# A change to a kernel

A Trainium2 kernel in Tile. Each change is traced through the code before it is run; then its result is given, and at the end why.

## The reference

~~~python
import math
import jax, jax.numpy as jnp
from jax import lax
import numpy as np
D_MODEL = 1024
BATCH = 1
SEQ = 512
DEPTH = 2
DEC_BATCH = 8
DEC_SEQ = 4
PAST_LEN = 4096
PAGE_SIZE = 128
N_RET_HEADS = 4
HD_QK = 128
HD_V = 256
D_RET_QK = N_RET_HEADS * HD_QK
D_RET_V = N_RET_HEADS * HD_V
D_CONV = 1024
CONV_W = 3
D_FF = 2816
CHUNK = 128
ROPE_BASE = 10000.0
NORM_EPS = 1e-6
N_NORMS = 6
IN_SIZES = (D_RET_QK, D_RET_QK, D_RET_V, D_RET_V, D_CONV, D_CONV, D_CONV, 2 * D_MODEL)
N_IN = sum(IN_SIZES)
kernel_name = "retention_shortconv_gated_hybrid_step"
def rmsnorm(x, g):
    xf = x.astype(jnp.float32)
    y = xf * lax.rsqrt(jnp.mean(xf * xf, axis=-1, keepdims=True) + NORM_EPS)
    return (y * g.astype(jnp.float32)).astype(x.dtype)
def head_rmsnorm(x):
    xf = x.astype(jnp.float32)
    return (xf * lax.rsqrt(jnp.mean(xf * xf, axis=-1, keepdims=True) + NORM_EPS)).astype(x.dtype)
def swiglu(x, w_up, w_down):
    gate, up = jnp.split(x @ w_up, 2, axis=-1)
    return (jax.nn.silu(gate) * up) @ w_down
def rotary(x, pos):
    d = x.shape[-1]
    half = d // 2
    inv_freq = ROPE_BASE ** (-(jnp.arange(half, dtype=jnp.float32) * 2.0 / d))
    ang = pos.astype(jnp.float32)[:, None] * inv_freq[None, :]
    cos = jnp.cos(ang)[None, :, None, :]
    sin = jnp.sin(ang)[None, :, None, :]
    xf = x.astype(jnp.float32)
    x1, x2 = xf[..., :half], xf[..., half:]
    return jnp.concatenate([x1 * cos - x2 * sin, x2 * cos + x1 * sin], axis=-1).astype(x.dtype)
def log_gammas():
    gam = 1.0 - jnp.exp(jnp.linspace(math.log(1.0 / 32), math.log(1.0 / 512), N_RET_HEADS, dtype=jnp.float32))
    return jnp.log(gam)
def retention(q, k, v, s0):
    B, T, H, _ = q.shape
    C = math.gcd(T, CHUNK)
    n = T // C
    lg = log_gammas()
    idx = jnp.arange(C, dtype=jnp.float32)
    diff = idx[:, None] - idx[None, :]
    dmat = jnp.where(diff[None] >= 0, jnp.exp(jnp.maximum(diff, 0.0)[None] * lg[:, None, None]), 0.0)
    xi = jnp.exp((idx[:, None] + 1.0) * lg[None, :])[None, :, :, None]
    zeta = jnp.exp((C - 1.0 - idx)[:, None] * lg[None, :])[None, :, :, None]
    g_chunk = jnp.exp(C * lg)[None, :, None, None]
    def to_chunks(t):
        return t.astype(jnp.float32).reshape(B, n, C, H, t.shape[-1]).transpose(1, 0, 2, 3, 4)
    def step(s, blk):
        qc, kc, vc = blk
        scores = jnp.einsum('bihd,bjhd->bhij', qc, kc) * dmat[None]
        inner = jnp.einsum('bhij,bjhe->bihe', scores, vc)
        cross = jnp.einsum('bihd,bhde->bihe', qc, s) * xi
        s_new = g_chunk * s + jnp.einsum('bjhd,bjhe->bhde', kc * zeta, vc)
        return s_new, inner + cross
    s_fin, o = lax.scan(step, s0.astype(jnp.float32), (to_chunks(q), to_chunks(k), to_chunks(v)))
    o = o.transpose(1, 0, 2, 3, 4).reshape(B, T, H, HD_V)
    return o.astype(v.dtype), s_fin.astype(s0.dtype)
def short_conv(a, buf, w):
    T = a.shape[1]
    full = jnp.concatenate([buf.astype(a.dtype), a], axis=1)
    z = sum(w[i] * full[:, i:i + T] for i in range(CONV_W))
    return z, full[:, -(CONV_W - 1):]
def mixer(u, pos, s0, buf0, w_in, conv_w, w_ret_out, w_conv_out, w_o):
    B, T, _ = u.shape
    proj = u @ w_in
    cuts = [int(c) for c in np.cumsum(IN_SIZES)[:-1]]
    q, k, v, g, bg, cg, xc, gates = jnp.split(proj, cuts, axis=-1)
    q = rotary(q.reshape(B, T, N_RET_HEADS, HD_QK), pos)
    k = rotary(k.reshape(B, T, N_RET_HEADS, HD_QK), pos) * (HD_QK ** -0.5)
    v = v.reshape(B, T, N_RET_HEADS, HD_V)
    o, s_new = retention(q, k, v, s0)
    o = head_rmsnorm(o).reshape(B, T, D_RET_V)
    o_ret = (jax.nn.silu(g) * o) @ w_ret_out
    z, buf_new = short_conv(cg * xc, buf0, conv_w)
    o_conv = (bg * z) @ w_conv_out
    gate_r, gate_c = jnp.split(jax.nn.sigmoid(gates), 2, axis=-1)
    merged = gate_r * o_ret + gate_c * o_conv
    return merged @ w_o, s_new, buf_new
def layer(x, pos, s0, buf0, norms, w_ffn1_up, w_ffn1_down, w_in, conv_w, w_ret_out, w_conv_out, w_o,
          w_ffn2_up, w_ffn2_down):
    h = x + 0.5 * rmsnorm(swiglu(rmsnorm(x, norms[0]), w_ffn1_up, w_ffn1_down), norms[1])
    m, s_new, buf_new = mixer(rmsnorm(h, norms[2]), pos, s0, buf0, w_in, conv_w, w_ret_out, w_conv_out, w_o)
    h = h + rmsnorm(m, norms[3])
    h = h + 0.5 * rmsnorm(swiglu(rmsnorm(h, norms[4]), w_ffn2_up, w_ffn2_down), norms[5])
    return h, s_new, buf_new
def setup_inputs(seed: int = 0) -> dict:
    key = jax.random.key(seed)
    ks = jax.random.split(key, 16)
    f32 = jnp.float32
    def nrm(k, shape, scale):
        return jax.random.normal(k, shape, f32) * scale
    return {
        "x_prompt": nrm(ks[0], (BATCH, SEQ, D_MODEL), 1.0),
        "x_sample": nrm(ks[1], (DEC_BATCH, DEC_SEQ, D_MODEL), 1.0),
        "state_ret": nrm(ks[2], (DEPTH, DEC_BATCH, N_RET_HEADS, HD_QK, HD_V), 1.0),
        "state_conv": nrm(ks[3], (DEPTH, DEC_BATCH, CONV_W - 1, D_CONV), 0.5),
        "norms": 1.0 + nrm(ks[4], (DEPTH, N_NORMS, D_MODEL), 0.05),
        "w_ffn1_up": nrm(ks[5], (DEPTH, D_MODEL, 2 * D_FF), D_MODEL ** -0.5),
        "w_ffn1_down": nrm(ks[6], (DEPTH, D_FF, D_MODEL), D_FF ** -0.5),
        "w_in": nrm(ks[7], (DEPTH, D_MODEL, N_IN), D_MODEL ** -0.5),
        "conv_w": nrm(ks[8], (DEPTH, CONV_W, D_CONV), CONV_W ** -0.5),
        "w_ret_out": nrm(ks[9], (DEPTH, D_RET_V, D_MODEL), D_RET_V ** -0.5),
        "w_conv_out": nrm(ks[10], (DEPTH, D_CONV, D_MODEL), D_CONV ** -0.5),
        "w_o": nrm(ks[11], (DEPTH, D_MODEL, D_MODEL), D_MODEL ** -0.5),
        "w_ffn2_up": nrm(ks[12], (DEPTH, D_MODEL, 2 * D_FF), D_MODEL ** -0.5),
        "w_ffn2_down": nrm(ks[13], (DEPTH, D_FF, D_MODEL), D_FF ** -0.5),
    }
def reference(x_prompt, x_sample, state_ret, state_conv, norms, w_ffn1_up, w_ffn1_down, w_in, conv_w,
              w_ret_out, w_conv_out, w_o, w_ffn2_up, w_ffn2_down):
    pos_p = jnp.arange(SEQ, dtype=jnp.int32)
    pos_s = PAST_LEN + jnp.arange(DEC_SEQ, dtype=jnp.int32)
    yp, ys = x_prompt, x_sample
    sp_list, bp_list, ss_list, bs_list = [], [], [], []
    for l in range(DEPTH):
        params = (norms[l], w_ffn1_up[l], w_ffn1_down[l], w_in[l], conv_w[l], w_ret_out[l], w_conv_out[l],
                  w_o[l], w_ffn2_up[l], w_ffn2_down[l])
        s0_p = jnp.zeros((BATCH, N_RET_HEADS, HD_QK, HD_V), x_prompt.dtype)
        b0_p = jnp.zeros((BATCH, CONV_W - 1, D_CONV), x_prompt.dtype)
        yp, sp, bp = layer(yp, pos_p, s0_p, b0_p, *params)
        ys, ss, bs = layer(ys, pos_s, state_ret[l], state_conv[l], *params)
        sp_list.append(sp); bp_list.append(bp); ss_list.append(ss); bs_list.append(bs)
    ret_state_prompt = jnp.stack(sp_list)
    conv_state_prompt = jnp.stack(bp_list)
    ret_state_sample = jnp.stack(ss_list)
    conv_state_sample = jnp.stack(bs_list)
    return (yp, ys, ret_state_prompt, conv_state_prompt, ret_state_sample, conv_state_sample)
_drawn_inputs = setup_inputs
def setup_inputs(seed=0):
    import zlib
    import numpy as np
    out = dict(_drawn_inputs(seed))
    spreads = {}
    factors = {}
    for name, (base, spread) in spreads.items():
        noise = np.random.default_rng([zlib.crc32(name.encode()), seed]).standard_normal(out[name].shape)
        drawn = base * np.exp(spread * noise) if base else spread * noise
        out[name] = __import__('jax').numpy.asarray(drawn.astype(out[name].dtype))
    for name, factor in factors.items():
        out[name] = (out[name] * factor).astype(out[name].dtype)
    return out
~~~

## The kernel

This version passes the check below. Parts that the changes do not touch are left out, as marked.

~~~python
import math
from contextlib import ExitStack
import numpy as np
import concourse.bass as bass
import concourse.tile as tile
from concourse import mybir
F32 = mybir.dt.float32
F32R = mybir.dt.float32r
AF = mybir.ActivationFunctionType
ALU = mybir.AluOpType
DM = 1024
SEQ = 512
DEPTH = 2
NB = 8
TS = 4
NS = NB * TS
NT = SEQ + NS
HALF = NT // 2
# ... lines 19 to 21 left out
DV = 256
DFF = 2816
P = 128
KT = DM // P
FT = DFF // P
PARTS = [(0, 8), (8, 15), (15, 22)]
# ... lines 28 to 42 stand in the diff
    return np.log(gam.astype(np.float64)).astype(np.float32)
def f32exp(x):
    return np.exp(x.astype(np.float32).astype(np.float64)).astype(np.float32)
def constant_table():
    c = np.zeros((P, C_END), np.float32)
    half = DQK // 2
# ... lines 49 to 52 left out
    c[:half, C_COS:C_COS + NT] = cos
    c[half:, C_COS:C_COS + NT] = cos
    c[:half, C_SIN:C_SIN + NT] = sin
    c[half:, C_SIN:C_SIN + NT] = -sin
    lg = log_gammas()
    idx = np.arange(P, dtype=np.float32)
    for h in range(NH):
        c[:, C_XI + h * P:C_XI + (h + 1) * P] = f32exp((idx + 1) * lg[h])[None, :]
        diff = idx[None, :] - idx[:, None]
        c[:, C_DM + h * P:C_DM + (h + 1) * P] = np.where(diff >= 0, f32exp(np.maximum(diff, 0) * lg[h]), 0)
        c[:, C_ZETA + h] = f32exp((P - 1 - idx) * lg[h])
        c[:, C_ZS + h * TS:C_ZS + (h + 1) * TS] = f32exp((TS - 1 - idx[:TS]) * lg[h])[None, :]
        row, col = np.arange(P) % NS, np.arange(NS)
        d = (col[None, :] % TS - row[:, None] % TS).astype(np.float32)
# ... lines 67 to 73 stand in the diff
    for b in range(NB):
        c[:, C_MB + b] = (np.arange(P) % NS) // TS == b
    c[:, C_NEG] = -((np.arange(P) // NS) % 2)
    return c
class Job:
    def __init__(self, w, mv, evac, before=None, after=None):
        self.w, self.mv, self.evac, self.before, self.after = w, mv, evac, before, after
class Trunk:
    def __init__(self, ctx, tc, a):
        self.tc, self.nc, self.a = tc, tc.nc, a
        self.cp = ctx.enter_context(tc.tile_pool(name="const", bufs=1))
        self.up = ctx.enter_context(tc.tile_pool(name="act", bufs=U_BUFS))
        self.tp = ctx.enter_context(tc.tile_pool(name="tmp", bufs=T_BUFS))
        self.wp = ctx.enter_context(tc.tile_pool(name="wts", bufs=1))
        self.pp = ctx.enter_context(tc.tile_pool(name="psum", bufs=1, space=bass.MemoryType.PSUM))
        self.uid = 0
        self.jobs = []
        self.n_loaded = self.n_prepped = 0
        self.raw, self.hl = {}, {}
        self.side = []
        self.clock = self.side_at = 0.0
    def name(self, s):
        self.uid += 1
        return f"{s}_{self.uid}"
    def u(self, s, dt=F32, shape=None):
        return self.up.tile(shape or [P, NT], dt, tag="u", name=self.name(s))
# ... lines 100 to 108 stand in the diff
        return slice(half * HALF, (half + 1) * HALF)
    def load(self, upto):
        while self.n_loaded < min(upto, len(self.jobs)):
            w = self.jobs[self.n_loaded].w
            n = w.shape[1]
            r = self.wp.tile([P, 1024], F32, tag="raw", bufs=RAW_BUFS, name=self.name("raw"))
# ... lines 115 to 121 stand in the diff
            r, n = self.raw.pop(i)
# ... lines 123 to 129 stand in the diff
    def mm(self, ps, w, x, start, stop):
        self.nc.tensor.matmul(out=ps[:, :HALF], lhsT=w, rhs=x, start=start, stop=stop)
    def step(self, i, k, nk, mv, banks):
        hi, lo = self.hl[i]
        ks = slice(k * P, (k + 1) * P)
        xh, xl = mv
        for half, ps in banks:
            self.mm(ps, hi[:, ks], xh[:, self.hs(half)], k == 0, False)
            self.mm(ps, hi[:, ks], xl[:, self.hs(half)], False, False)
        for half, ps in banks:
            self.mm(ps, lo[:, ks], xh[:, self.hs(half)], False, k == nk - 1)
        self.clock += 3 * len(banks) * 0.1157
    def run(self, i):
        j = self.jobs[i]
        self.prep(i + 1 + LOOK)
        if j.before:
            j.before()
        mv = j.mv()
        banks = [(0, self.ps()), (1, self.ps())]
        for k, m in enumerate(mv):
# ... lines 150 to 162 stand in the diff
            nc.scalar.activation(out=acc[:, self.hs(half)], in_=src, func=AF.Square)
            return
        q = self.t("sq")
        nc.scalar.activation(out=q, in_=src, func=AF.Square)
        a = acc[:, self.hs(half)]
        if f == KT - 1:
            nc.vector.scalar_tensor_tensor(out=a, in0=q, scalar=EPS * DM / P, in1=a, op0=ALU.add, op1=ALU.add)
        elif pool:
            nc.gpsimd.tensor_tensor(out=a, in0=a, in1=q, op=ALU.add)
        else:
            nc.vector.tensor_tensor(out=a, in0=a, in1=q, op=ALU.add)
# ... lines 174 to 180 stand in the diff
        nc.scalar.activation(out=q, in_=y, func=AF.Square)
        nc.vector.scalar_tensor_tensor(out=q, in0=ps[:, :HALF], scalar=-0.5 / d, in1=q, op0=ALU.mult, op1=ALU.mult)
        nc.vector.scalar_tensor_tensor(out=out[:, self.hs(half)], in0=q, scalar=1.5, in1=y, op0=ALU.add, op1=ALU.mult)
    def split(self, hi, lo, x, sl):
        self.nc.scalar.activation(out=hi[:, sl], in_=x[:, sl], func=AF.Copy)
# ... lines 186 to 196 stand in the diff
        up, down = a["w_up"], a["w_down"]
        jobs = []
        ph["y"] = {}
        for pi, (p0, p1) in enumerate(PARTS):
            hh = {}
            def pair(i, hh=hh):
                st = {}
                def mv():
                    return list(zip(ph["xh"], ph["xl"]))
# ... lines 206 to 222 stand in the diff
            def dn(m, pi=pi, p0=p0, p1=p1, hh=hh):
                last = pi == len(PARTS) - 1
                def mv():
                    return [hh[i] for i in range(p0, p1)]
                def ev(half, ps):
                    s = self.hs(half)
                    if pi == 0:
                        if half == 0:
                            ph["y"][m] = self.u("y")
                        nc.scalar.activation(out=ph["y"][m][:, s], in_=ps[:, :HALF], func=AF.Copy)
                    else:
                        y = ph["y"][m][:, s]
                        nc.vector.tensor_tensor(out=y, in0=ps[:, :HALF], in1=y, op=ALU.add)
                        if last:
                            self.y_stats(ph, m, half)
                return Job(down[l, n, m, :, p0 * P:p1 * P], mv, ev)
            jobs += [dn(m) for m in range(KT)]
        return jobs
    def y_stats(self, ph, m, half):
        if m == 0 and half == 0:
            ph["yacc"] = self.u("yacc")
        self.square_sum(ph["yacc"], half, ph["y"][m][:, self.hs(half)], m)
    def mix_jobs(self, ph):
        nc, a = self.nc, self.a
        l = ph["l"]
        w = a["w_in"]
        jobs = []
        ret, rhl, bz, bzhl, rm, mhl = {}, {}, {}, {}, {}, {}
        ph["y"] = {}
        ph["ret"] = ret
        def mv():
            return list(zip(ph["xh"], ph["xl"]))
        def rot(half, ps, dst, s):
            sl = self.hs(half)
            t = self.t("rot")
            d = dst[:, sl]
            cr, sr = ph["cosr"], ph["sinr"]
            nc.vector.scalar_tensor_tensor(out=d, in0=ps[:, :HALF], scalar=s, in1=cr[:, sl], op0=ALU.mult, op1=ALU.mult)
            for o, i in ((slice(64, 128), slice(0, 64)), (slice(0, 64), slice(64, 128))):
                nc.vector.scalar_tensor_tensor(out=t[o, :], in0=ps[i, :HALF], scalar=s, in1=sr[i, sl],
                                               op0=ALU.mult, op1=ALU.mult)
            nc.vector.tensor_tensor(out=d, in0=d, in1=t, op=ALU.add)
        def head(h):
            st = {"h": h, "v": {}, "sg": {}}
            def ev_q(half, ps):
                if half == 0:
                    st["q"] = self.u("q")
                rot(half, ps, st["q"], 1.0)
            def ev_k(half, ps):
                if half == 0:
                    st["k"] = self.u("k")
# ... lines 274 to 296 left out
        def conv(f):
            st = {}
            def ev_cg(half, ps):
                t = st[half] = self.t("cg")
                nc.vector.tensor_tensor(out=t, in0=ps[:, :HALF], in1=ph["r2"][:, self.hs(half)], op=ALU.mult)
            def ev_xc(half, ps):
                if half == 0:
                    A = st["A"] = self.u("A")
                    S = st["S"] = self.tp.tile([P, NB, 6], F32, tag="as", bufs=2, name=self.name("as"))
                    nc.gpsimd.memset(A[:, 0:2], 0.0)
                    nc.gpsimd.tensor_copy(S[:, :, 0:2], ph["sc"][:, f])
                A, S = st["A"], st["S"]
# ... lines 309 to 312 left out
                if half == 1:
# ... lines 314 to 317 left out
                    cw = [self.cw[:, (l * 3 + i) * KT + f:(l * 3 + i) * KT + f + 1] for i in range(3)]
# ... lines 319 to 327 left out
            def ev_bg(half, ps):
                s = self.hs(half)
                t = self.t("bg")
                nc.vector.tensor_tensor(out=t, in0=ps[:, :HALF], in1=ph["r"][:, s], op=ALU.mult)
                nc.vector.tensor_tensor(out=st["z"][:, s], in0=st["z"][:, s], in1=t, op=ALU.mult)
                if half == 1:
                    bz[f] = st["z"]
                    if f >= 3:
                        split_bz(f)
            return [Job(w[l, I_CG + f], mv, ev_cg), Job(w[l, I_XC + f], mv, ev_xc), Job(w[l, I_BG + f], mv, ev_bg)]
        def split_bz(f):
            bzhl[f] = (self.u("bh", F32R), self.u("bl", F32R))
            self.split(*bzhl[f], bz.pop(f), slice(0, NT))
        def split_ret(f):
            rhl[f] = (self.u("rh", F32R), self.u("rl", F32R))
            self.split(*rhl[f], ret.pop(f), slice(0, NT))
        def out_pair(m, wi, wo, hl, last):
            st = {}
            def ev_gate(half, ps):
                if half == 0:
                    st["g"] = self.u("gate")
                s = self.hs(half)
                g = st["g"][:, s]
                nc.vector.tensor_tensor(out=g, in0=ps[:, :HALF], in1=ph["r"][:, s], op=ALU.mult)
                nc.scalar.activation(out=g, in_=g, func=AF.Sigmoid)
            def ev_out(half, ps):
                s = self.hs(half)
                g = st["g"][:, s]
                nc.vector.tensor_tensor(out=g, in0=ps[:, :HALF], in1=g, op=ALU.mult)
# ... lines 357 to 367 stand in the diff
                split_ret(f)
# ... lines 369 to 374 stand in the diff
                    ph["y"][m] = self.u("y")
                nc.scalar.activation(out=ph["y"][m][:, self.hs(half)], in_=ps[:, :HALF], func=AF.Copy)
                self.y_stats(ph, m, half)
            return Job(a["w_o"][l, m], lambda: [mhl[f] for f in range(KT)], ev)
        def out_states():
# ... lines 380 to 387 stand in the diff
        jobs[first].before = ready_ret
        first = len(jobs)
        for f in range(3, KT):
            jobs += conv(f)
        jobs[first].before = ready_conv
# ... lines 393 to 403 stand in the diff
    def mix_tables(self, ph, half):
        nc, s = self.nc, self.hs(half)
# ... lines 406 to 412 stand in the diff
        q, k, v, sg = st["q"], st["k"], st["v"], st["sg"]
        ident = self.c(C_ID, P)
        gam4 = float(self.g_sample[h])
        gamc = float(self.g_chunk[h])
        S = slice(SEQ, NT)
# ... lines 418 to 420 left out
        def every_b(at):
            return self.c(at, TS).unsqueeze(1).to_broadcast([P, NB, TS])
        kz, qx = self.tp.tile([P, NS], F32, tag="s", bufs=4, name=self.name("kz")), None
        nc.vector.tensor_tensor(out=bj(kz), in0=bj(k[:, S]), in1=every_b(C_ZS + h * TS), op=ALU.mult)
# ... lines 425 to 428 left out
        nc.vector.tensor_tensor(out=k4[:, :, 1], in0=kb, in1=k4[:, :, 0].bitcast(F32), op=ALU.subtract)
        for e in range(2):
# ... lines 431 to 433 left out
            nc.vector.tensor_tensor(out=v4[:, 1], in0=vb, in1=v4[:, 0].bitcast(F32), op=ALU.subtract)
        kr = self.u("kr")
        nc.vector.tensor_copy(kr[:, 0:128].rearrange("p (i t) -> p i t", i=4), k[:, S].unsqueeze(1).to_broadcast([P, 4, NS]))
        qx = self.tp.tile([P, NS], F32, tag="s", bufs=4, name=self.name("qx"))
# ... lines 438 to 444 left out
        def split_state(g):
            hi, lo = d["hl", g] = self.u("s0h", F32R, [P, 2, DV]), self.u("s0l", F32R, [P, 2, DV])
# ... lines 447 to 450 left out
        def s_transposes():
# ... lines 452 to 464 left out
        def s_scores():
# ... lines 466 to 476 left out
        def s_group(g):
            px, py = self.misc(), self.misc()
            hi, lo = d.pop(("hl", g))
            n = 0
            for b in range(2):
                lhsT = self.qm[:, (2 * g + b) * P:(2 * g + b + 1) * P]
                for x in (hi, lo):
                    nc.tensor.matmul(out=px[:, :DV], lhsT=lhsT, rhs=x[:, b], start=n == 0, stop=n == 3 and g != 0)
                    n += 1
            if g == 0:
                nc.tensor.matmul(out=px[:, :DV], lhsT=self.l1, rhs=d["v4"][:, :DV], start=False, stop=True)
            for b in range(2):
                nc.tensor.matmul(out=py[:, b * DV:(b + 1) * DV], lhsT=d["kb", g // 2][:, (2 * g + b) % 4],
                                 rhs=d["v4"][:, :DV], start=True, stop=True)
            self.clock += 0.7
            oc = d["oc"][:64, :DV]
            if g == 0:
                nc.scalar.activation(out=oc, in_=px[:64, :DV], func=AF.Copy)
            else:
                nc.vector.tensor_tensor(out=oc, in0=px[:64, :DV], in1=oc, op=ALU.add)
            s0 = d.pop(("s0", g))
            flat = s0.rearrange("p b e -> p (b e)")
            nc.vector.scalar_tensor_tensor(out=flat, in0=flat, scalar=gam4, in1=py, op0=ALU.mult, op1=ALU.add)
            nc.gpsimd.dma_start(out=a["ret_s"][l, 2 * g:2 * g + 2, h].rearrange("b d e -> d b e"), in_=s0)
            if g + 2 < 4:
                load_state(g + 2)
            if g + 1 < 4:
                split_state(g + 1)
            if g == 1:
                k_masks(1)
        def p_tk():
# ... lines 508 to 513 left out
        def p_tv(i):
            ps = self.misc()
            for c in range(2):
                for e in range(2):
                    at = (2 * i + c) * P
                    nc.tensor.transpose(ps[:, (2 * c + e) * P:(2 * c + e + 1) * P], v[e][:, at:at + P], ident)
            self.clock += 0.44
            d["vn", i] = self.u("vn")
            nc.scalar.activation(out=d["vn", i][:, :SEQ], in_=ps, func=AF.Copy)
        def p_scores():
# ... lines 524 to 536 left out
        def vn(c, e0, e1):
            at = (c % 2) * DV
# ... lines 539 to 541 left out
        def p_states(i):
            ps = self.misc()
            for c in (2 * i, 2 * i + 1):
                nc.tensor.matmul(out=ps[:, (c % 2) * DV:(c % 2 + 1) * DV], lhsT=d["kn"][:, c * P:(c + 1) * P],
                                 rhs=vn(c, 0, DV), start=True, stop=True)
            self.clock += 0.87
            d["S", i] = self.u("S")
            for c in (2 * i, 2 * i + 1):
                u = ps[:, (c % 2) * DV:(c % 2 + 1) * DV]
                if c == 0:
                    nc.vector.tensor_copy(state(1), u)
                else:
                    nc.vector.scalar_tensor_tensor(out=state(c + 1), in0=state(c), scalar=gamc, in1=u,
                                                   op0=ALU.mult, op1=ALU.add)
            if i == 1:
                nc.gpsimd.dma_start(out=a["ret_p"][l, h], in_=state(4))
        def p_out(e):
            ps = self.misc()
            for c in range(4):
                cs = slice(c * P, (c + 1) * P)
                nc.tensor.matmul(out=ps[:, cs], lhsT=vn(c, e * P, (e + 1) * P), rhs=d["sc"][:, cs],
                                 start=True, stop=c == 0)
                if c:
                    nc.tensor.matmul(out=ps[:, cs], lhsT=state(c)[:, e * P:(e + 1) * P], rhs=d["qx"][:, cs],
                                     start=False, stop=True)
            self.clock += 1.52
            d["o", e] = self.u("o")
            nc.scalar.activation(out=d["o", e][:, :SEQ], in_=ps, func=AF.Copy)
        def s_out():
            ps = self.misc()
            for e in range(2):
                nc.tensor.matmul(out=ps[:, e * P:(e + 1) * P], lhsT=d["oc"][:64, e * P:(e + 1) * P],
                                 rhs=self.c(C_SEL, P, 64), start=True, stop=True)
            self.clock += 0.44
            d["acc"] = self.u("hacc")
            q1 = self.u("hsq")
            for e in range(2):
                nc.scalar.activation(out=d["o", e][:, S], in_=ps[:, e * P:e * P + NS], func=AF.Copy)
            nc.scalar.activation(out=d["acc"], in_=d["o", 0], func=AF.Square)
            nc.scalar.activation(out=q1, in_=d["o", 1], func=AF.Square)
            nc.vector.scalar_tensor_tensor(out=d["acc"], in0=q1, scalar=EPS * DV / P, in1=d["acc"],
                                           op0=ALU.add, op1=ALU.add)
            for e in range(2):
                nc.gpsimd.tensor_tensor(out=sg[e], in0=d["o", e], in1=sg[e], op=ALU.mult)
        def h_norm():
            rh = self.u("rh")
            for half in range(2):
                self.rstd(d["acc"], half, rh, DV)
            for e in range(2):
                nc.vector.tensor_tensor(out=sg[e], in0=sg[e], in1=rh, op=ALU.mult)
# ... lines 592 to 681 stand in the diff
        self.g_chunk = f32exp(np.float32(P) * lg)
        self.g_sample = f32exp(np.float32(TS) * lg)
        self.const = self.cp.tile([P, C_END], F32, tag="ct", name="ct")
        self.par = self.cp.tile([P, DEPTH * 6 * KT], F32, tag="par", name="par")
        self.cw = self.cp.tile([P, DEPTH * 3 * KT], F32, tag="cw", name="cw")
# ... lines 687 to 707 stand in the diff
        for ph in phases:
# ... lines 709 to 727 stand in the diff
        with tc.manual_schedule():
            t.trunk()
def tiles_of(w):
    *b, k, m = w.shape
    w = w.reshape(*b, k // P, P, m // P, P)
    n = len(b)
    return np.ascontiguousarray(w.transpose(*range(n), n + 2, n + 1, n, n + 3)).reshape(*b, m // P, P, k)
def kernel(**inputs):
# ... lines 736 to 738 left out
    x = np.concatenate([i["x_prompt"].reshape(SEQ, DM), i["x_sample"].reshape(NS, DM)], 0)
    arrays = {
        "x": np.ascontiguousarray(x.T).reshape(KT, P, NT),
        "state_ret": np.ascontiguousarray(i["state_ret"]),
        "state_conv": np.ascontiguousarray(
            i["state_conv"].reshape(DEPTH, NB, 2, KT, P).transpose(0, 4, 3, 1, 2)),
        "norms": np.ascontiguousarray(i["norms"].reshape(DEPTH * 6 * KT, P).T),
        "conv_w": np.ascontiguousarray(i["conv_w"].reshape(DEPTH * 3 * KT, P).T),
        "consts": constant_table(),
# ... lines 748 to 754 left out
    outs = {
        "y": (KT, P, NT),
# ... lines 757 to 777 left out
~~~

## The check

Each version is built for the chip and then run in the instruction-level simulator with its race detector on. The run must end, and the outputs must be finite and agree with the reference within bounds. A version can fail by a data race, a semaphore race, a deadlock, NaN or inf, wrong values, a read of memory that it has not written, or a refusal by the build. The simulator fills memory that was never written with NaN and refuses most reads of bytes that still belong to an earlier tile. Tile gives a tile its slot at its first write; tiles of one tag take their slots in the order in which the code first writes them, while other ready work may be reordered; a deadlock over slots is found when the kernel is built.

## Change 1, to the kernel above

~~~diff
--- before.py
+++ after.py
@@ -28,15 +28,16 @@
 EPS = 1e-6
 QK_SCALE = DQK ** -0.5
 C_COS, C_SIN, C_XI, C_DM = 0, 544, 1088, 1600
-C_ID, C_ONE, C_SEL = 2112, 2240, 2368
-C_ZETA, C_ZS, C_MS, C_MB, C_NEG = 2496, 2500, 2516, 2644, 2652
-C_END = 2656
+C_ID, C_SEL = 2112, 2240
+C_ZETA, C_ZS, C_MS, C_MB, C_NEG = 2368, 2372, 2388, 2516, 2524
+C_END = 2528
 I_Q, I_K, I_V, I_G, I_BG, I_CG, I_XC, I_GR, I_GC = 0, 4, 8, 16, 24, 32, 40, 48, 56
 RAW_BUFS = 3
 HL_BUFS = 6
 LOOK = 4
-U_BUFS = 57
-T_BUFS = 8
+U_BUFS = 47
+T_BUFS = 12
+TAIL = 5
 def log_gammas():
     lin = np.linspace(math.log(1.0 / 32), math.log(1.0 / 512), NH, dtype=np.float32)
     gam = np.float32(1.0) - np.exp(lin.astype(np.float64)).astype(np.float32)
@@ -67,7 +68,6 @@
         same = (col[None, :] // TS == row[:, None] // TS) & (d >= 0)
         c[:, C_MS + h * NS:C_MS + (h + 1) * NS] = np.where(same, f32exp(np.maximum(d, 0) * lg[h]), 0)
     c[:, C_ID:C_ID + P] = np.eye(P)
-    c[:, C_ONE:C_ONE + P] = 1
     for i in range(NS):
         c[i, C_SEL + i] = 1
         c[NS + i, C_SEL + i] = 1
@@ -100,9 +100,9 @@
     def t(self, s, dt=F32):
         return self.tp.tile([P, HALF], dt, tag="t", name=self.name(s))
     def ps(self):
-        return self.pp.tile([P, 512], F32, tag="mm", bufs=6, name=self.name("mm"))
+        return self.pp.tile([P, 512], F32, tag="mm", bufs=4, name=self.name("mm"))
     def misc(self):
-        return self.pp.tile([P, 512], F32, tag="misc", bufs=2, name=self.name("misc"))
+        return self.pp.tile([P, 512], F32, tag="misc", bufs=4, name=self.name("misc"))
     def c(self, at, n, rows=P):
         return self.const[:rows, at:at + n]
     def hs(self, half):
@@ -115,7 +115,7 @@
             self.nc.sync.dma_start(out=r[:, :n], in_=w)
             self.raw[self.n_loaded] = (r, n)
             self.n_loaded += 1
-    def prep(self, upto):
+    def prep(self, upto, eng=None):
         while self.n_prepped < min(upto, len(self.jobs)):
             i = self.n_prepped
             self.load(i + 1)
@@ -123,7 +123,7 @@
             hi = self.wp.tile([P, 1024], F32R, tag="whi", bufs=HL_BUFS, name=self.name("whi"))
             lo = self.wp.tile([P, 1024], F32R, tag="wlo", bufs=HL_BUFS, name=self.name("wlo"))
             self.nc.scalar.activation(out=hi[:, :n], in_=r[:, :n], func=AF.Copy)
-            self.nc.vector.tensor_tensor(out=lo[:, :n], in0=r[:, :n], in1=hi[:, :n].bitcast(F32), op=ALU.subtract)
+            (eng or self.nc.vector).tensor_tensor(out=lo[:, :n], in0=r[:, :n], in1=hi[:, :n].bitcast(F32), op=ALU.subtract)
             self.hl[i] = (hi, lo)
             self.n_prepped += 1
             self.load(i + 1 + RAW_BUFS)
@@ -150,13 +150,16 @@
             self.step(i, k, len(mv), m, banks)
             self.tick()
         for half, ps in banks:
-            j.evac(half, ps)
+            self.evac(j, half, ps)
         if j.after:
             j.after()
+    def evac(self, j, half, ps):
+        rest = j.evac(half, ps)
+        if rest:
+            rest()
     def tick(self, drain=False):
         while self.side and (drain or self.clock - self.side_at >= self.side[0][0]):
             self.side.pop(0)[1]()
-            self.side_at = self.clock
     def square_sum(self, acc, half, src, f, pool=True):
         nc = self.nc
         if f == 0:
@@ -174,7 +177,7 @@
     def rstd(self, acc, half, out, d):
         nc = self.nc
         ps = self.misc()
-        nc.tensor.matmul(out=ps[:, :HALF], lhsT=self.c(C_ONE, P), rhs=acc[:, self.hs(half)], start=True, stop=True)
+        nc.tensor.matmul(out=ps[:, :HALF], lhsT=self.ones, rhs=acc[:, self.hs(half)], start=True, stop=True)
         self.clock += 0.457
         y, q = self.t("y0"), self.t("yq")
         nc.scalar.activation(out=y, in_=ps[:, :HALF], func=AF.Abs_reciprocal_sqrt, scale=1.0 / d)
@@ -186,11 +189,6 @@
         self.nc.vector.tensor_tensor(out=lo[:, sl], in0=x[:, sl], in1=hi[:, sl].bitcast(F32), op=ALU.subtract)
     def gain(self, l, n, f):
         return self.par[:, (l * 6 + n) * KT + f:(l * 6 + n) * KT + f + 1]
-    def scaled_split(self, hi, lo, f, half, g):
-        nc, s = self.nc, self.hs(half)
-        nc.scalar.activation(out=hi[:, s], in_=self.x[f][:, s], func=AF.Copy, scale=g)
-        nc.vector.scalar_tensor_tensor(out=lo[:, s], in0=self.x[f][:, s], scalar=g, in1=hi[:, s].bitcast(F32),
-                                       op0=ALU.mult, op1=ALU.subtract)
     def ffn_jobs(self, ph):
         nc, a = self.nc, self.a
         l, n = ph["l"], ph["n"]
@@ -206,17 +204,19 @@
                 def ev_gate(half, ps):
                     g = st[half] = self.t("sg")
                     nc.vector.tensor_tensor(out=g, in0=ps[:, :HALF], in1=ph["r"][:, self.hs(half)], op=ALU.mult)
-                    nc.scalar.activation(out=g, in_=g, func=AF.Silu)
+                    return lambda: nc.scalar.activation(out=g, in_=g, func=AF.Silu)
                 def ev_up(half, ps):
                     if half == 0:
                         hh[i] = (self.u("hh", F32R), self.u("hl", F32R))
                     s = self.hs(half)
                     t = self.t("tu")
                     nc.vector.tensor_tensor(out=t, in0=ps[:, :HALF], in1=ph["r"][:, s], op=ALU.mult)
-                    nc.vector.tensor_tensor(out=t, in0=t, in1=st[half], op=ALU.mult)
                     hi, lo = hh[i]
-                    nc.scalar.activation(out=hi[:, s], in_=t, func=AF.Copy)
-                    nc.vector.tensor_tensor(out=lo[:, s], in0=t, in1=hi[:, s].bitcast(F32), op=ALU.subtract)
+                    def rest():
+                        nc.vector.tensor_tensor(out=t, in0=t, in1=st[half], op=ALU.mult)
+                        nc.scalar.activation(out=hi[:, s], in_=t, func=AF.Copy)
+                        nc.vector.tensor_tensor(out=lo[:, s], in0=t, in1=hi[:, s].bitcast(F32), op=ALU.subtract)
+                    return rest
                 return [Job(up[l, n, i], mv, ev_gate), Job(up[l, n, FT + i], mv, ev_up)]
             for i in range(p0, p1):
                 jobs += pair(i)
@@ -357,11 +357,17 @@
                 if not last:
                     rm[m] = st["g"]
                     return
-                if half == 0:
+                if half == 0 and (m < 3 or m == KT - 1):
                     mhl[m] = (self.u("mh", F32R), self.u("ml", F32R))
                 nc.vector.tensor_tensor(out=g, in0=rm[m][:, s], in1=g, op=ALU.add)
-                self.split(*mhl[m], st["g"], s)
+                if m in mhl:
+                    self.split(*mhl[m], st["g"], s)
+                else:
+                    rm[m] = st["g"]
             return [Job(w[l, wi + m], mv, ev_gate), Job(wo[l, m], lambda: [hl[f] for f in range(KT)], ev_out)]
+        def square_r():
+            ph["r2"] = self.u("r2")
+            nc.gpsimd.tensor_tensor(out=ph["r2"], in0=ph["r"], in1=ph["r"], op=ALU.mult)
         def ready_ret():
             self.tick(drain=True)
             for f in range(KT):
@@ -369,6 +375,10 @@
         def ready_conv():
             for f in range(3):
                 split_bz(f)
+        def ready_merged():
+            for m in range(3, KT - 1):
+                mhl[m] = (self.u("mh", F32R), self.u("ml", F32R))
+                self.split(*mhl[m], rm.pop(m), slice(0, NT))
         def wo(m):
             def ev(half, ps):
                 if half == 0:
@@ -380,8 +390,10 @@
             nc.gpsimd.dma_start(out=a["conv_out"][l], in_=ph["cs"])
         for h in range(NH):
             jobs += head(h)
+        first = len(jobs)
         for f in range(3):
             jobs += conv(f)
+        jobs[first].before = square_r
         first = len(jobs)
         for m in range(KT):
             jobs += out_pair(m, I_GR, a["w_ret_out"], rhl, False)
@@ -393,11 +405,12 @@
         jobs[-1].after = out_states
         for m in range(KT):
             jobs += out_pair(m, I_GC, a["w_conv_out"], bzhl, True)
+        jobs[-1].before = ready_merged
         jobs += [wo(m) for m in range(KT)]
         return jobs
     def mix_start(self, ph):
         nc, l = self.nc, ph["l"]
-        ph["cosr"], ph["sinr"], ph["r2"] = self.u("cosr"), self.u("sinr"), self.u("r2")
+        ph["cosr"], ph["sinr"] = self.u("cosr"), self.u("sinr")
         ph["sc"] = self.tp.tile([P, KT, NB, 2], F32, tag="sc", bufs=1, name=self.name("sc"))
         ph["cs"] = self.tp.tile([P, KT, 18], F32, tag="cs", bufs=1, name=self.name("cs"))
         nc.gpsimd.dma_start(out=ph["sc"], in_=self.a["state_conv"][l])
@@ -406,7 +419,6 @@
         r = ph["r"][:, s]
         nc.vector.tensor_tensor(out=ph["cosr"][:, s], in0=r, in1=self.c(C_COS, NT)[:, s], op=ALU.mult)
         nc.vector.tensor_tensor(out=ph["sinr"][:, s], in0=r, in1=self.c(C_SIN, NT)[:, s], op=ALU.mult)
-        nc.gpsimd.tensor_tensor(out=ph["r2"][:, s], in0=r, in1=r, op=ALU.mult)
     def retention(self, ph, st):
         nc, a = self.nc, self.a
         h, l = st["h"], ph["l"]
@@ -592,90 +604,173 @@
                 ph["ret"][2 * h + e] = sg[e]
             d.clear()
         self.side_at = self.clock
-        self.side += [(1.5, s_transposes), (1.0, s_scores)]
-        self.side += [(2.0, lambda g=g: s_group(g)) for g in range(4)]
-        self.side += [(1.5, p_tk), (1.0, lambda: p_tv(0)), (1.0, lambda: p_tv(1)), (1.0, p_scores),
-                      (1.0, lambda: p_states(0)), (1.0, lambda: p_states(1)),
-                      (2.0, lambda: p_out(0)), (1.5, lambda: p_out(1)), (1.5, s_out), (4.0, h_norm)]
-    def run_part(self, i, half):
-        j = self.jobs[i]
-        mv = j.mv()
+        self.side += [(1.5, s_transposes), (3.0, p_tk), (4.5, s_scores), (6.0, lambda: p_tv(0)), (7.5, lambda: s_group(0)),
+                      (9.0, lambda: p_tv(1)), (11.5, lambda: s_group(1)), (13.0, p_scores), (15.5, lambda: s_group(2)),
+                      (17.0, lambda: p_states(0)), (19.5, lambda: s_group(3)), (21.0, lambda: p_states(1)),
+                      (24.0, lambda: p_out(0)), (26.5, lambda: p_out(1)), (29.0, s_out), (34.0, h_norm)]
+    def run_part(self, i, half, mid=None, at=0):
+        mv = self.jobs[i].mv()
         ps = self.ps()
         for k, m in enumerate(mv):
             self.step(i, k, len(mv), m, [(half, ps)])
+            if mid and k == at:
+                mid()
         return ps
-    def post_chain(self, ph, nxt, f, half):
-        nc, s = self.nc, self.hs(half)
-        t = self.t("yg")
-        nc.vector.scalar_tensor_tensor(out=t, in0=ph["y"][f][:, s], scalar=self.gpost(ph, f), in1=ph["ry"][:, s],
-                                       op0=ALU.mult, op1=ALU.mult)
-        nc.vector.tensor_tensor(out=self.x[f][:, s], in0=self.x[f][:, s], in1=t, op=ALU.add)
-        if nxt is None:
-            nc.sync.dma_start(out=self.a["y"][f, :, s], in_=self.x[f][:, s])
-        else:
-            self.pre_chain(nxt, f, half)
-    def pre_chain(self, nxt, f, half):
-        if half == 0:
-            if f == 0:
-                nxt["xh"], nxt["xl"] = [], []
-                nxt["acc"], nxt["r"] = self.u("acc"), self.u("r")
-            nxt["xh"].append(self.u("xh", F32R))
-            nxt["xl"].append(self.u("xl", F32R))
-        self.scaled_split(nxt["xh"][f], nxt["xl"][f], f, half, self.gain(nxt["l"], nxt["pre"], f))
-        self.square_sum(nxt["acc"], half, self.x[f][:, self.hs(half)], f)
     def gpost(self, ph, f):
         at = (ph["l"] * 3 + ph["pre"] // 2) * KT + f
         return self.gp[:, at:at + 1]
-    def head_jobs(self, nxt, i0, half, mid=None):
-        banks = [self.ps() for _ in range(3)]
+    def pre_tiles(self, nxt):
+        nxt["acc"], nxt["r"] = self.u("acc"), self.u("r")
+        nxt["xh"] = [self.u("xh", F32R) for _ in range(KT)]
+        nxt["xl"] = [self.u("xl", F32R) for _ in range(KT)]
+    def pre_hi(self, nxt, f, half):
+        s = self.hs(half)
+        self.nc.scalar.activation(out=nxt["xh"][f][:, s], in_=self.x[:, f, s], func=AF.Copy,
+                                  scale=self.gain(nxt["l"], nxt["pre"], f))
+    def pre_lo(self, nxt, f, half):
+        s = self.hs(half)
+        self.nc.vector.scalar_tensor_tensor(
+            out=nxt["xl"][f][:, s], in0=self.x[:, f, s], scalar=self.gain(nxt["l"], nxt["pre"], f),
+            in1=nxt["xh"][f][:, s].bitcast(F32), op0=ALU.mult, op1=ALU.subtract)
+    def pre_sum(self, nxt, f, half):
+        self.square_sum(nxt["acc"], half, self.x[:, f, self.hs(half)], f)
+    def chain(self, ph, nxt, half):
+        nc, s = self.nc, self.hs(half)
+        ts = {}
+        def scale(f):
+            t = ts[f] = self.t("yg")
+            nc.vector.scalar_tensor_tensor(out=t, in0=ph["y"][f][:, s], scalar=self.gpost(ph, f), in1=ph["ry"][:, s],
+                                           op0=ALU.mult, op1=ALU.mult)
+        def add(f):
+            x = self.x[:, f, s]
+            nc.vector.tensor_tensor(out=x, in0=x, in1=ts.pop(f), op=ALU.add)
+            if nxt is None:
+                nc.sync.dma_start(out=self.a["y"][f, :, s], in_=x)
+            else:
+                self.pre_hi(nxt, f, half)
+        def finish(f):
+            self.pre_lo(nxt, f, half)
+            self.pre_sum(nxt, f, half)
+        plan = [(f, 0, scale, f) for f in range(KT)]
+        plan += [(f + 1, 1, add, f) for f in range(KT)]
+        if nxt is not None:
+            plan += [(f + 2, 2, finish, f) for f in range(KT)]
+        at = 0
+        for t, _, fn, f in sorted(plan, key=lambda p: p[:2]):
+            if int(t) > at:
+                yield int(t)
+                at = int(t)
+            fn(f)
+        yield at + 1
+    def head_jobs(self, nxt, i0, half, hooks):
+        banks = [self.ps() if 3 * half + n < 4 else self.misc() for n in range(3)]
         for k in range(KT):
             for n in range(3):
                 self.step(i0 + n, k, KT, (nxt["xh"][k], nxt["xl"][k]), [(half, banks[n])])
-            if mid and k == 1:
-                mid()
+            if k in hooks:
+                hooks[k]()
         return banks
     def boundary(self, ph, nxt, i):
-        tail = [i, i + 1, i + 2]
-        self.prep(i + 3)
+        pool = self.nc.gpsimd
+        tail = [i + n for n in range(TAIL)]
+        self.prep(i + HL_BUFS)
+        self.nc.scalar.preload_act_table(AF.Abs_reciprocal_sqrt)
+        ph["ry"] = self.u("ry")
         for n in tail:
-            self.jobs[n].evac(0, self.run_part(n, 0))
-        self.prep(i + 5)
-        self.jobs[tail[0]].evac(1, self.run_part(tail[0], 1))
-        ph["ry"] = self.u("ry")
-        self.rstd(ph["yacc"], 0, ph["ry"], DM)
-        ps1 = self.run_part(tail[1], 1)
-        ps2 = self.run_part(tail[2], 1)
-        for f in range(KT):
-            self.post_chain(ph, nxt, f, 0)
-            if f == 2:
-                self.jobs[tail[1]].evac(1, ps1)
-            if f == 4:
-                self.jobs[tail[2]].evac(1, ps2)
+            self.evac(self.jobs[n], 0, self.run_part(n, 0))
+        parts = [self.run_part(tail[0], 1, lambda: self.rstd(ph["yacc"], 0, ph["ry"], DM), 5)]
+        parts += [self.run_part(n, 1) for n in tail[1:]]
+        self.evac(self.jobs[tail[0]], 1, parts[0])
+        if nxt is not None:
+            self.pre_tiles(nxt)
+        for step in self.chain(ph, nxt, 0):
+            if step % 2 == 0 and step // 2 < TAIL:
+                self.evac(self.jobs[tail[step // 2]], 1, parts[step // 2])
+                self.prep(min(i + HL_BUFS + step // 2, i + TAIL + 3), pool)
         if nxt is None:
             self.rstd(ph["yacc"], 1, ph["ry"], DM)
-            for f in range(KT):
-                self.post_chain(ph, nxt, f, 1)
+            for _ in self.chain(ph, nxt, 1):
+                pass
             return
-        self.prep(i + 6)
+        ch = self.chain(ph, nxt, 1)
         def mid():
             self.rstd(ph["yacc"], 1, ph["ry"], DM)
-            for f in range(KT):
-                self.post_chain(ph, nxt, f, 1)
-        self.enter(nxt, i + 3, mid)
-    def enter(self, nxt, i0, mid):
+            for step in ch:
+                if step == 3:
+                    self.prep(i + TAIL + 4, pool)
+                if step == 7:
+                    break
+        self.enter(nxt, i + TAIL, {3: mid}, ch)
+    def enter(self, nxt, i0, hooks, ch):
+        nc = self.nc
         if nxt["kind"] == "mix":
             self.mix_start(nxt)
-        banks = [self.head_jobs(nxt, i0, 0, mid)]
+        def free(banks):
+            ts = []
+            for ps in banks:
+                t = self.t("out")
+                nc.scalar.activation(out=t, in_=ps[:, :HALF], func=AF.Copy)
+                ts.append(t)
+            return ts
+        outs = [free(self.head_jobs(nxt, i0, 0, hooks))]
         self.rstd(nxt["acc"], 0, nxt["r"], DM)
-        def tables():
-            self.rstd(nxt["acc"], 1, nxt["r"], DM)
-        banks.append(self.head_jobs(nxt, i0, 1))
-        tables()
+        for _ in ch:
+            pass
+        self.prep(i0 + 5, nc.gpsimd)
+        outs.append(free(self.head_jobs(nxt, i0, 1, {})))
+        self.rstd(nxt["acc"], 1, nxt["r"], DM)
+        self.prep(i0 + 6)
         for half in range(2):
             if nxt["kind"] == "mix":
                 self.mix_tables(nxt, half)
             for n in range(3):
-                self.jobs[i0 + n].evac(half, banks[half][n])
+                self.evac(self.jobs[i0 + n], half, outs[half][n])
+    def begin(self, ph):
+        nc, a = self.nc, self.a
+        nc.sync.dma_start(out=self.par, in_=a["norms"])
+        xin = a["x"].rearrange("f p t -> p f t")
+        raw = [self.wp.tile([P, 1024], F32, tag="raw", bufs=RAW_BUFS, name=self.name("raw")) for _ in range(3)]
+        hl = self.hl
+        for n in range(3):
+            hl[n] = (self.wp.tile([P, 1024], F32R, tag="whi", bufs=HL_BUFS, name=self.name("whi")),
+                     self.wp.tile([P, 1024], F32R, tag="wlo", bufs=HL_BUFS, name=self.name("wlo")))
+        self.pre_tiles(ph)
+        A, B = self.hs(0), self.hs(1)
+        for g in range(2):
+            fs, ks = slice(4 * g, 4 * g + 4), slice(512 * g, 512 * g + 512)
+            nc.sync.dma_start(out=self.x[:, fs, A], in_=xin[:, fs, A])
+            for n in range(3):
+                nc.sync.dma_start(out=raw[n][:, ks], in_=self.jobs[n].w[:, ks])
+        for g in range(2):
+            fs = slice(4 * g, 4 * g + 4)
+            nc.sync.dma_start(out=self.x[:, fs, B], in_=xin[:, fs, B])
+        self.n_loaded = self.n_prepped = 3
+        for g in range(2):
+            ks = slice(512 * g, 512 * g + 512)
+            for n in range(4):
+                self.pre_hi(ph, 4 * g + n, 0)
+                self.pre_lo(ph, 4 * g + n, 0)
+                if n < 3:
+                    hi, lo = hl[n]
+                    nc.scalar.activation(out=hi[:, ks], in_=raw[n][:, ks], func=AF.Copy)
+                    nc.vector.tensor_tensor(out=lo[:, ks], in0=raw[n][:, ks], in1=hi[:, ks].bitcast(F32), op=ALU.subtract)
+        self.load(6)
+        for f in range(KT):
+            self.pre_sum(ph, f, 0)
+        for f in range(KT):
+            self.pre_hi(ph, f, 1)
+            self.pre_lo(ph, f, 1)
+        self.prep(4)
+        for f in range(KT):
+            self.pre_sum(ph, f, 1)
+        self.enter(ph, 0, {}, ())
+        nc.sync.dma_start(out=self.const, in_=a["consts"])
+        nc.sync.dma_start(out=self.cw, in_=a["conv_w"])
+        for l in range(DEPTH):
+            for n, s in ((0, 0.5), (1, 1.0), (2, 0.5)):
+                src = self.par[:, (l * 6 + 2 * n + 1) * KT:(l * 6 + 2 * n + 2) * KT]
+                nc.vector.tensor_scalar(out=self.gp[:, (l * 3 + n) * KT:(l * 3 + n + 1) * KT], in0=src, scalar1=s,
+                                        scalar2=None, op0=ALU.mult)
     def trunk(self):
         nc, a = self.nc, self.a
         lg = log_gammas()
@@ -687,21 +782,11 @@
         self.gp = self.cp.tile([P, DEPTH * 3 * KT], F32, tag="gp", name="gp")
         self.qm = self.cp.tile([P, NB * (P + TS)], F32R, tag="qm", name="qm")
         self.l1 = self.cp.tile([P, P], F32R, tag="l1", name="l1")
-        nc.scalar.dma_start(out=self.par, in_=a["norms"])
-        self.x = []
-        for f in range(KT):
-            x = self.u("x")
-            nc.scalar.dma_start(out=x, in_=a["x"][f])
-            self.x.append(x)
-        nc.scalar.dma_start(out=self.const, in_=a["consts"])
-        nc.scalar.dma_start(out=self.cw, in_=a["conv_w"])
+        self.x = self.cp.tile([P, KT, NT], F32, tag="x", name="x")
+        self.ones = self.cp.tile([P, P], F32, tag="ones", name="ones")
+        nc.gpsimd.memset(self.ones, 1.0)
         nc.gpsimd.memset(self.qm.bitcast(F32), 0.0)
         nc.gpsimd.memset(self.l1.bitcast(F32), 0.0)
-        for l in range(DEPTH):
-            for n, s in ((0, 0.5), (1, 1.0), (2, 0.5)):
-                src = self.par[:, (l * 6 + 2 * n + 1) * KT:(l * 6 + 2 * n + 2) * KT]
-                nc.vector.tensor_scalar(out=self.gp[:, (l * 3 + n) * KT:(l * 3 + n + 1) * KT], in0=src, scalar1=s,
-                                        scalar2=None, op0=ALU.mult)
         phases, starts = [], []
         for l in range(DEPTH):
             phases += [dict(kind="ffn", l=l, n=0, pre=0), dict(kind="mix", l=l, pre=2), dict(kind="ffn", l=l, n=1, pre=4)]
@@ -709,19 +794,12 @@
             starts.append(len(self.jobs))
             self.jobs += self.mix_jobs(ph) if ph["kind"] == "mix" else self.ffn_jobs(ph)
         starts.append(len(self.jobs))
-        self.load(RAW_BUFS)
-        first = phases[0]
-        for half in range(2):
-            for f in range(KT):
-                self.pre_chain(first, f, half)
-            if half == 0:
-                self.prep(3)
-        self.enter(first, 0, None)
+        self.begin(phases[0])
         for n, ph in enumerate(phases):
             i1 = starts[n + 1]
-            for i in range(starts[n] + 3, i1 - 3):
+            for i in range(starts[n] + 3, i1 - TAIL):
                 self.run(i)
-            self.boundary(ph, phases[n + 1] if n + 1 < len(phases) else None, i1 - 3)
+            self.boundary(ph, phases[n + 1] if n + 1 < len(phases) else None, i1 - TAIL)
 def build(nc, dram):
     with tile.TileContext(nc) as tc, ExitStack() as ctx:
         t = Trunk(ctx, tc, dram)
~~~

### Trace

1. The diff, hunk by hunk.
   - Constants: C_ONE is dropped, offsets move down by 128, C_END becomes 2528, U_BUFS 57→47, T_BUFS 8→12, TAIL=5.
   - PSUM tags: "mm" 6→4, "misc" 2→4.
   - `prep` takes an engine for the `lo` subtraction.
   - `run` goes through `evac`, which calls a returned closure. `tick` no longer moves `side_at`.
   - `rstd` uses `self.ones`; `scaled_split` goes.
   - FFN evacuations return a second part.
   - `out_pair`: `mhl` is allocated early only for m<3 and m=7; other m store into `rm`. `ready_merged` is new.
   - `r2` moves to `square_r`; side work gets absolute times in a new order.
   - `boundary`, `enter`, `chain`, `head_jobs` and `begin` are new or rewritten. `x` becomes one const tile.

2. SBUF in bytes per partition, changed tiles only. "u" loses 10 × 2176 = 21760. `x` adds 8·544·4 = 17408, `ones` adds 512, the constants lose 512, and "t" adds 4 × 1088 = 4352. The net is −21760+17408+512−512+4352 = 0, so space is exactly as in the passing kernel. PSUM is 4+4 = 8 banks of 2 KiB, the whole of PSUM.

3. Constant offsets. C_SEL 2240+128=2368, C_ZETA +4=2372, C_ZS +16=2388, C_MS +4·32=2516, C_MB +8=2524, and C_NEG +4 ends at 2528, its one column fitting. `self.ones` is memset in `trunk` before `begin`, so `rstd` reads written bytes. Closed.

4. Start-up. Does anything read before its load? `par` is loaded first in `begin`; `pre_hi` reads it as gain. `x` half A and raw 0..2 come in two groups of four features and 512 columns, and the conversions use the same `ks`. `self.const`, `cw` and `gp` are written after `enter`. The first phase is an FFN, whose `enter` needs only `r`, `ones`, weights and `x`; the first `gpost` is in the first boundary. `n_loaded = n_prepped = 3` agrees with the three hand-made jobs, and `load(6)` reuses the three raw slots after their readers. Closed.

5. Weight slots, six per tag. At a boundary `prep(i+6)` fills jobs i..i+5. Step 2 of the chain preps i+6, in the slot of tail[0], whose last matmul is in `parts[0]`. Step 4 preps i+7, taking tail[1]. The `mid` hook preps i+8 (slot of i+2), and `enter` preps i+9 and i+10 (slots of i+3, i+4). All those matmuls precede. The next `run(i0+3)` preps i0+6 and i0+7 over i0 and i0+1, finished in `head_jobs`. Closed.

6. PSUM in `boundary`. `parts` makes five half-1 tiles of "mm" with four slots, and the first evacuation stands after all five. Can the fifth get a bank? Its first matmul waits for the release of `parts[0]`. That evacuation, `self.evac(self.jobs[tail[0]], 1, parts[0])`, runs on the Vector and Scalar engines and needs `y`, `yacc` and a "t" tile, none of which comes from tail[4]. The only work between is `rstd` for half 0, which needs half-0 sums. Neither waits for tail[4], so there is no cycle. The "misc" tile of `rstd` is separate. Then `head_jobs` takes 3 "mm" for half 0, and one "mm" and two "misc" for half 1, all copied out by `free`. Closed under the stated slot rule.

7. `mid` placement: `k == at` with at=5. A last-part down job has 22−15 = 7 steps, k=0..6, so k=5 occurs; a `wo` job has 8. The chain yields 1..10 with a next phase; even steps 2, 4, 6, 8 evacuate tail 1..4. Without one it yields 1..9, and 2, 4, 6, 8 still occur. So `yacc` half 1 is complete before the second `rstd`. Closed.

8. "t" tiles, 12 slots. `outs` holds up to 6. The `rstd` pair, chain remainder and first evacuations add a few short-lived ones; in an FFN the `sg` of pair 1 stays for both halves. The held total stays below 12 with slots taken from a free pool. Closed.

9. New operands. Evacuations at `enter` now read an SBUF "t" tile of 272 columns through `ps[:, :HALF]`, which fits. In `rot`, `in0=ps[i, :HALF]` and `in1=sr[i, sl]` are both in SBUF but start on the same partition, 0 or 64, so the quadrant hazard of two SBUF inputs that the Trainium skill (VectorE page) describes does not arise. GpSimd work in `prep` and `square_r` touches only SBUF. `preload_act_table` has no definition in sight.

10. Side work. One job of 8 steps is 8·6·0.1157 = 5.55 on the clock; the six jobs of a head are about 33.3, and side work adds several units itself. `h_norm` at 34.0 is therefore reached within about a head, and `ready_ret` drains the rest. The order keeps p_tk and p_tv before p_scores and p_states, and all s_group before `s_out`. Bodies are partly left out, so exact "u" peaks in retention cannot be formed.

11. `out_pair` with last=True, by hand. Before: `in0=rm[m][:, s]` is the retention branch's gated output for both halves. Now take m=3, the second pass, and its out job through `run`: half 0 first, then half 1.
   - Half 0: `if half == 0 and (m < 3 or m == KT - 1)` is false, so 3 is not in `mhl`. `in0=rm[m][:, s]` reads the first pass's tile, columns 0..271, and g = ret + conv there: right. Then `else: rm[m] = st["g"]` rebinds `rm[3]` to this pass's own gate tile.
   - Half 1: `rm[m][:, s]` is now `st["g"][:, 272:544]`, the same bytes as `g`, which the previous line filled with gate_c·o_conv. The instruction computes g + g = 2·gate_c·o_conv. The term gate_r·o_ret for columns 272..543 is never read.

12. Could something rescue half 1? `rm` is one dict of `mix_jobs`; `st` belongs to the second `out_pair`, so no other reference to the first-pass tile remains in the printed lines. The rebinding is unguarded by half. `m in mhl` becomes true for 3..6 only in `ready_merged`, attached to `jobs[-1].before`, the out job of m=7, after all four have been evacuated. `ready_merged` then splits these tiles, wrong in half 1, over `slice(0, NT)`. m=0..2 and m=7 are in `mhl` before the test and never rebind, so they stay right.

13. Size. Four of eight merged feature tiles, 512 of 1024 features, are wrong for tokens 272..543: the later half of the prompt and all 32 sample tokens. `w_o` mixes them into every feature, and `rmsnorm` with norms[3] does not cancel a changed direction. Both layers do it, so `y` and the layer-1 states are far off. All bytes involved are written, so values stay finite.

14. "u" at the merge, with 47 slots: xh/xl 16, bz pairs 16, r 1. By m=6 come mhl 6, the tiles of 3..7 and one spare, about 45. `ready_merged` comes after the last gate job, whose matmuls are the last to read xh/xl. It fits.

15. Weighing. The rebinding of `rm[m]` in half 0 is certain on every schedule and gives finite wrong numbers. Possible but unproved are a slot deadlock in the omitted retention lines, or a build refusal over the table preload; either would come first. Nothing printed establishes them. The forecast is wrong values from the merged half-1 tiles m=3..6.

Verdict before the run: it gives wrong values (chance of passing: 3 in 100).

### Result

The version gave wrong values.

~~~text
output 0 (1, 512, 1024): relative error 3.522e-01 (under 2e-2 is asked for); farthest at (0, 287, 179): 1.521876573562622 for -3.5527095794677734
output 1 (8, 4, 1024): relative error 5.281e-01 (under 2e-2 is asked for); farthest at (1, 1, 831): 4.822164535522461 for 0.38336676359176636
output 2 (2, 1, 4, 128, 256): relative error 2.946e-01 (under 2e-2 is asked for); farthest at (1, 0, 3, 60, 94): -0.051943838596343994 for 2.555995464324951
output 3 (2, 1, 2, 1024): relative error 3.025e-01 (under 2e-2 is asked for); farthest at (1, 0, 0, 755): 2.102476119995117 for -0.3926388621330261
output 4 (2, 8, 4, 128, 256): relative error 6.663e-02 (under 2e-2 is asked for); farthest at (1, 2, 3, 83, 83): -0.06633192300796509 for -0.7175065875053406
output 5 (2, 8, 2, 1024): relative error 3.478e-01 (under 2e-2 is asked for); farthest at (1, 4, 0, 834): 0.515882134437561 for -3.197181224822998
~~~

## Trying a fix

Step 11 found it: `rm[m] = st["g"]` in half 0 makes half 1 add `g` to itself. Position 287 in output 0 lies in half 1; outputs 2 to 5 are farthest off at layer index 1. A repair can delay the rebinding until half 1 has read the retention tile.

~~~diff
--- before.py
+++ after.py
@@ -363,5 +363,5 @@
                 if m in mhl:
                     self.split(*mhl[m], st["g"], s)
-                else:
+                elif half == 1:
                     rm[m] = st["g"]
             return [Job(w[l, wi + m], mv, ev_gate), Job(wo[l, m], lambda: [hl[f] for f in range(KT)], ev_out)]
~~~

Both halves now read the first-pass tile, and only after the second addition does `rm[m]` name the merged tile that `ready_merged` splits. The first-pass tile stays in its "u" slot for one more addition, before the next gate tile asks for a slot, so the count of 47 should hold. The failing version already built and ran without a race. What remains is a second numeric error, likely only in left-out lines, that these large errors hid. Chance of passing: 92 in 100.

The patched version passed the check.

The pass confirms that both halves' additions now read the retention tile and that no second error exceeds the bounds for these inputs; the patched version was not run on a chip. The patch cures the fault and gives up only the earlier release of the first-pass tile, which now waits for the half-1 addition. The forecast placed a possible second error likely in left-out lines, which was a guess; the run showed none. Delaying the rebinding is one repair and not the only one: storing the merged tile under another name would also leave `rm[m]` intact for half 1.

## Why change 1 failed

The deciding rule comes from the code: a dictionary entry is looked up when the line runs, so `rm[m]` names whatever the last call stored. Before the change the last pass never stored into `rm`; it split each half at once, so both lookups found the first pass's tile. The wrong operand is in the instruction itself, so a chip would compute it too (not run).

The trace in hindsight. Steps 11 and 12 decided it, and their conclusions hold. One detail of step 12 is false: the `st` of the first `out_pair` still names the first-pass tile, but nothing in the second pass reads through it. One detail of step 6 is false: for m = 3 the `yacc` sum in that evacuation runs on GpSimd, by `elif pool:` in `square_sum`. The bank itself is read only by the Vector or Scalar engine, so the step's conclusion stands.

Step 14's 45 holds at m = 6, though m = 2 reaches 46 of 47. Step 8 asserted its "t" total without a sum, and step 10 rested on left-out bodies. Step 9 left `preload_act_table` open. The failing version's outputs were compared, so the build refusal and slot deadlock that step 15 left open did not occur, and the patched version passed as well.

To carry over. When a change stores a result back into a dictionary that the same callback reads, run the callback for each half in order and check which tile the second call looks up.
